# A change to a kernel

A Trainium2 kernel in Tile for eight cores. Each change is traced through the code before it is run; then its result is given, and at the end why.

## The inputs

From the reference program:

~~~python
D_MODEL = 2048
BATCH = 1
SEQ = 128
DEPTH = 1
DEC_BATCH = 1
DEC_SEQ = 256
PAST_LEN = 128
GRID_W = 64
GLA_HEADS = 4
GLA_DK = 128
GLA_DV = 256
GLA_KEY_WIDTH = GLA_HEADS * GLA_DK
GLA_VAL_WIDTH = GLA_HEADS * GLA_DV
GLA_RANK = 16
GLA_TAU = 16.0
FOURIER_GROUPS = 4
FOURIER_GROUP_DIM = 256
FOURIER_WIDTH = FOURIER_GROUPS * FOURIER_GROUP_DIM
IN_COLS = 2 * GLA_KEY_WIDTH + 2 * GLA_VAL_WIDTH + 2 * GLA_RANK + FOURIER_WIDTH
FFN_HIDDEN = ((8 * D_MODEL + 3 * 256 - 1) // (3 * 256)) * 256
N_MOD = 6
EPS = 1e-6
kernel_name = "hybrid_gla_fnet_diffusion_step"
_drawn_inputs = setup_float32
def setup_float32(seed: int = 0) -> dict:
    key = jax.random.key(0)
    ks = jax.random.split(key, 32)
    f32 = jnp.float32
    nrm = lambda i, shape, s: (jax.random.normal(ks[i], shape, f32) * s)
    gain = lambda i, shape: 1.0 + 0.05 * jax.random.normal(ks[i], shape, f32)
    st_shape = (DEC_BATCH, DEPTH, GLA_HEADS, GLA_DK, GLA_DV)
    return {
        'x_prompt': nrm(0, (BATCH, SEQ, D_MODEL), 1.0),
        'x_sample': nrm(1, (DEC_BATCH, DEC_SEQ, D_MODEL), 1.0),
        'state_gla_fwd': nrm(2, st_shape, 1.0),
        'state_gla_bwd': nrm(3, st_shape, 1.0),
        'c': nrm(4, (DEC_BATCH, D_MODEL), 1.0),
        'c_ctx': nrm(5, (D_MODEL,), 1.0),
        'w_ada': nrm(6, (DEPTH, D_MODEL, N_MOD * D_MODEL), D_MODEL ** -0.5),
        'b_ada': nrm(7, (DEPTH, N_MOD * D_MODEL), 0.02),
        'norm_pre_mix': gain(8, (DEPTH, D_MODEL)),
        'norm_post_mix': gain(9, (DEPTH, D_MODEL)),
        'norm_pre_ffn': gain(10, (DEPTH, D_MODEL)),
        'norm_post_ffn': gain(11, (DEPTH, D_MODEL)),
        'w_in': nrm(12, (DEPTH, D_MODEL, IN_COLS), D_MODEL ** -0.5),
        'w_a2_fwd': nrm(13, (DEPTH, GLA_RANK, GLA_KEY_WIDTH), GLA_RANK ** -0.5),
        'b_a_fwd': nrm(14, (DEPTH, GLA_KEY_WIDTH), 0.1),
        'w_a2_bwd': nrm(15, (DEPTH, GLA_RANK, GLA_KEY_WIDTH), GLA_RANK ** -0.5),
        'b_a_bwd': nrm(16, (DEPTH, GLA_KEY_WIDTH), 0.1),
        'gla_out_norm': gain(17, (DEPTH, GLA_HEADS, GLA_DV)),
        'w_br_gla': nrm(18, (DEPTH, GLA_VAL_WIDTH, D_MODEL), GLA_VAL_WIDTH ** -0.5),
        'w_br_four': nrm(19, (DEPTH, FOURIER_WIDTH, D_MODEL), FOURIER_WIDTH ** -0.5),
        'w_gate': nrm(20, (DEPTH, D_MODEL, 2 * D_MODEL), D_MODEL ** -0.5),
        'b_gate': nrm(21, (DEPTH, 2 * D_MODEL), 0.02),
        'w_out': nrm(22, (DEPTH, D_MODEL, D_MODEL), D_MODEL ** -0.5),
        'w_ffn_gate': nrm(23, (DEPTH, D_MODEL, FFN_HIDDEN), D_MODEL ** -0.5),
        'w_ffn_up': nrm(24, (DEPTH, D_MODEL, FFN_HIDDEN), D_MODEL ** -0.5),
        'w_ffn_down': nrm(25, (DEPTH, FFN_HIDDEN, D_MODEL), FFN_HIDDEN ** -0.5),
    }
def setup_float32(seed=0):
    import zlib
    import numpy as np
    out = dict(_drawn_inputs(seed))
    spreads = {}
    factors = {'state_gla_fwd': 6.813, 'state_gla_bwd': 6.951, 'gla_out_norm': 3.031, 'b_gate': 8.0}
    for name, (base, spread) in spreads.items():
        noise = np.random.default_rng([zlib.crc32(name.encode()), seed]).standard_normal(out[name].shape)
        drawn = base * np.exp(spread * noise) if base else spread * noise
        out[name] = __import__('jax').numpy.asarray(drawn.astype(out[name].dtype))
    for name, factor in factors.items():
        out[name] = (out[name] * factor).astype(out[name].dtype)
    return out
def setup_inputs():
    return {k: jnp.asarray(v).astype(jnp.bfloat16) for k, v in setup_float32(0).items()}
~~~

## The kernel

This version passes the check below. Parts that the changes do not touch are left out, as marked.

~~~python
import contextlib
import numpy as np
import ml_dtypes
import concourse.bass as bass
from concourse import mybir
from concourse.kernels.custom_comms.operand import DstId, remote_transfer
from concourse.kernels.custom_comms.subchip_allgather import plan
from concourse.libnrt import PhysicalAddress
BF = mybir.dt.bfloat16
F32 = mybir.dt.float32
I32 = mybir.dt.int32
ACT = mybir.ActivationFunctionType
ALU = mybir.AluOpType
AX = ("core_a", "core_b", "hbm")
GROUPS = [list(range(8))]
D = 2048
KT = 16
T = 384
STREAMS = 6
EPS = 1e-6
def input_shard_spec():
    return {
        "w_br_gla": (None, None, AX),
        "w_br_four": (None, None, AX),
        "w_out": (None, AX, None),
        "w_ffn_gate": (None, None, AX),
        "w_ffn_up": (None, None, AX),
        "w_ffn_down": (None, AX, None),
    }
def _bf(a):
    return np.ascontiguousarray(a, dtype=np.float32).astype(ml_dtypes.bfloat16)
def _chunk_matrices():
    j = np.arange(128)[:, None]
    i = np.arange(128)[None, :]
    same = (j // 64) == (i // 64)
    mf = same & (j <= i)
    mb = same & (j >= i)
    rf = same & (j > i)
    rb = same & (j < i)
    return np.concatenate([mf, rf, mb, rb], axis=1).astype(np.float32)
def _dft(n, scale):
    k = np.arange(n)
    ang = 2.0 * np.pi * ((k[:, None] * k[None, :]) % n) / n
    return np.cos(ang) * scale, np.sin(ang) * scale
def kernel(tc, ins, outs):
    nc = tc.nc
# ... lines 47 to 58 left out
    with ectx, tc.manual_schedule(engines={mybir.EngineType.PE}):
        def mkpool(name, bufs=1, **kw):
            return ectx.enter_context(tc.tile_pool(name=name, bufs=bufs, **kw))
# ... lines 62 to 65 left out
        def ps():
            return pp.tile([128, 512], F32, name="bank", tag="bank")
        def psb():
            return pp.tile([128, 1024], BF, name="bankb", tag="bank")
        window = []
        WINDOW = 4
        def small(out, in_):
            return nc.sync.dma_start(out=out, in_=in_)
        def load(out, in_):
            ins_ = nc.sync.dma_start(out=out, in_=in_)
            if len(window) >= WINDOW:
                tc.add_manual_dep(
                    ins_.ins, window[-WINDOW].ins.name,
                    mybir.DependencyInfo(mybir.DependencyClass.Sync, mybir.DependencyReason.DATA), reason="load window")
            window.append(ins_)
        cnd = cpool.tile([44, 128], BF, name="cnd")
        vec = cpool.tile([69, 128], BF, name="vec")
        ident = cpool.tile([128, 128], BF, name="ident_sb")
        xo = wpool.tile([48, D], BF, name="xo", tag="foE")
        wlr = cpool.tile([128, KT, 32], BF, name="wlr")
# ... lines 86 to 92 left out
        half = pid % 2
        ppid = nc.gpsimd.partition_id()
        apid = nc.scalar.partition_id()
        vhead2 = nc.vector.partition_id() // 2 * 2
# ... lines 97 to 103 left out
        for i, n in enumerate(("norm_pre_mix", "norm_post_mix", "norm_pre_ffn", "norm_post_ffn")):
            nc.gpsimd.dma_start(out=vec[16 * i : 16 * i + 16], in_=ins[n][0].rearrange("(k f) -> k f", f=128))
        nc.gpsimd.dma_start(
            out=vec[64:68],
            in_=ins["b_gate"][0].rearrange("(s r) -> s r", s=2)[:, bass.ds(ppid * 256, 256)].rearrange("s (t f) -> s t f", f=128),
        )
        nc.gpsimd.dma_start(out=vec[68:69], in_=ins["gla_out_norm"][0].flatten()[bass.ds(ppid * 128, 128)].unsqueeze(0))
        wa2 = cpool.tile([33, 2, 128], BF, name="wa2")
        nc.vector.memset(wa2[:], 0.0)
        wa2v = {0: ins["w_a2_fwd"][0], 1: ins["w_a2_bwd"][0]}
        bav = {0: ins["b_a_fwd"], 1: ins["b_a_bwd"]}
        for d in range(2):
            nc.gpsimd.dma_start(out=wa2[16 * d : 16 * d + 16, d], in_=wa2v[d][:, bass.ds(ppid // 2 * 128, 128)])
            nc.gpsimd.dma_start(out=wa2[32:33, d], in_=bav[d][:, bass.ds(ppid // 2 * 128, 128)])
        ada_v = ins["w_ada"][0].rearrange("(k p) n -> p k n", p=128)
        early = wpool.tile([128, KT * 1024], BF, name="early")
# ... lines 120 to 123 left out
        wgu = wpool.tile([128, KT * 1408], BF, name="wgu")
        gu = [wgu[:, lo * KT : hi * KT].rearrange("p (k n) -> p k n", k=KT) for lo, hi in ((0, 384), (384, 1024), (1024, 1408))]
        ada4 = wgu[:, 1024 * KT : 1280 * KT].rearrange("p (k n) -> p k n", k=KT)
        win = wpool.tile([128, 2, KT, 128], BF, name="win", tag="wbr")
        win2 = wpool.tile([128, 2, KT, 128], BF, name="win2", tag="wout")
        def ld_ada(dst, s):
            for q in range(4):
                load(dst[:, 4 * q : 4 * q + 4], ada_v[:, 4 * q : 4 * q + 4, bass.ds(pid * 256 + s * D, 256)])
        for s in range(2):
            ld_ada(ada1[:, s], s)
        QK, V, G, FO = range(4)
        in_off = {QK: head * 128 + half * 512, V: pid * 128 + 1024, G: pid * 128 + 2048, FO: pid * 128 + 3104}
        def in_w(j):
            return win[:, j] if j < G else win2[:, j - G]
        def ld_in(j, lo=0, hi=4):
            for q in range(lo, hi):
                load(in_w(j)[:, 4 * q : 4 * q + 4], win_v[:, 4 * q : 4 * q + 4, bass.ds(in_off[j], 128)])
        ld_in(QK, 0, 2)
# ... lines 142 to 147 left out
        cm = cpool.tile([128, 512], BF, name="cm_sb")
        small(cm[:], cm_d[:, :])
        dcd = cpool.tile([128, 2, 2, 128], BF, name="dcd")
        small(dcd[:].rearrange("p k s n -> p k (s n)"), cd_d[bass.ds(half * 256, 256), :].rearrange("(k p) n -> p k n", p=128))
        dcp = cpool.tile([128, 256], BF, name="dcp")
        small(dcp[:], cp_d[:, :])
        st0 = cpool.tile([128, 2, 128], BF, name="st0")
        for d, n in enumerate(("state_gla_fwd", "state_gla_bwd")):
            small(st0[:, d].unsqueeze(1), ins[n][0, 0][bass.ds(head, 1), :, bass.ds(half * 128, 128)].rearrange("o k v -> k o v"))
        dcs = cpool.tile([128, 2, 512], BF, name="dcs")
        small(dcs[:], cs_d[:, :].rearrange("(k p) n -> p k n", p=128))
        smb = cpool.tile([128, 128], BF, name="smb")
# ... lines 160 to 164 left out
        wbr = wpool.tile([128, 2, 8, 256], BF, name="wbr", tag="wbr")
        wout = wpool.tile([128, 2, D], BF, name="wout", tag="wout")
        def ld_br():
            for i, n in ((1, "w_br_four"), (0, "w_br_gla")):
                for q in range(2):
                    load(wbr[:, i, 4 * q : 4 * q + 4], ins[n][0][512 * q : 512 * q + 512].rearrange("(k p) n -> p k n", p=128))
        def ld_out():
            for k in range(2):
                for q in range(2):
                    load(wout[:, k, q * 1024 : (q + 1) * 1024], ins["w_out"][0][128 * k : 128 * k + 128, q * 1024 : (q + 1) * 1024])
        def ld_ffn(lo, hi):
            gv, uv = (ins[n][0].rearrange("(k p) n -> p k n", p=128) for n in ("w_ffn_gate", "w_ffn_up"))
            for dst, src in ((gu[0], gv[:, :, 0:384]), (gu[1][:, :, 0:320], gv[:, :, 384:704]), (gu[1][:, :, 320:640], uv[:, :, 0:320]), (gu[2], uv[:, :, 320:704]))[lo:hi]:
                for q in range(4):
                    load(dst[:, 4 * q : 4 * q + 4], src[:, 4 * q : 4 * q + 4])
        def ld_down():
            nc.gpsimd.memset(wdn[0:64, 0], 0.0)
            for k in range(6):
                p0, r0_, n = (64, 0, 64) if k == 0 else (0, 128 * k - 64, 128)
                for q in range(2):
                    load(wdn[p0 : p0 + n, k, q * 1024 : (q + 1) * 1024], ins["w_ffn_down"][0][r0_ : r0_ + n, q * 1024 : (q + 1) * 1024])
            ld_ada(ada5, 5)
        ones = cpool.tile([128, 128], BF, name="ones")
        nc.vector.memset(ones[:], 1.0 / D)
        epsc = cpool.tile([128, 1], F32, name="epsc")
        nc.vector.memset(epsc[:], EPS)
        dummy = cpool.tile([128, 8], F32, name="dummy")
        nc.vector.memset(dummy[:], 0.0)
        def warm(i, func, after):
            nc.scalar.activation(dummy[0:1, i : i + 1], after, func, scale=0.0, bias=1.0)
        def after(i, ins_):
            for w in window[i : i + WINDOW]:
                follow(w, ins_)
        def follow(late, early):
            tc.add_manual_dep(late.ins, early.ins.name,
                              mybir.DependencyInfo(mybir.DependencyClass.Sync, mybir.DependencyReason.DATA), reason="exchange first")
        mhalf = cpool.tile([128, 3], F32, name="mhalf")
        nc.vector.memset(mhalf[:], -0.5)
        def rsq_pool(out, mean, w):
            u = tpool.tile([128, 3], F32, name="pu")
            nc.vector.tensor_scalar(u[:, 0:w], mean, EPS, None, ALU.add)
            nc.gpsimd.tensor_tensor(out, u[:, 0:w], mhalf[:, 0:w], ALU.pow)
        newton = []
        def rsq_newton(out, mean, w):
            u = tpool.tile([128, 16], F32, name="nu")
            y = tpool.tile([128, 16], F32, name="ny")
            t = tpool.tile([128, 16], F32, name="nt")
# ... lines 212 to 216 left out
            for i in range(2):
                v.tensor_tensor(t, y, y, ALU.mult)
                v.scalar_tensor_tensor(t, t, -0.5, u, ALU.mult, ALU.mult)
                v.scalar_tensor_tensor(out if i == 1 else y, t, 1.5, y, ALU.add, ALU.mult)
        def rsq_act(out, mean, w):
            nc.scalar.activation(out, mean, ACT.Sqrt, bias=epsc[:])
            nc.vector.reciprocal(out, out)
        count = [0]
        def next_stream():
            count[0] += 1
            return f"s{count[0] % STREAMS}"
        def allgather(every, mine):
            stream = next_stream()
            with tc.collective(replica_groups=GROUPS, shared_outs=[every], sems=1, stream=stream) as cc:
                (r,) = cc.sems
                inc = cc.remote_dma_broadcast_einops(every, mine, remote_sem=r, repeat="R p f -> S p R f")
                cc.wait_inc(r, inc, acquire=[every])
        def pairgather(every, mine):
            same = plan(2, 0) == plan(2, 1)
            with tc.collective(replica_groups=GROUPS, shared_outs=[every], sems=2, stream=next_stream()) as cc:
                arrived, passed = cc.sems
                told = cc.remote_sem_update_broadcast(passed).ins
                for arm in tc.SwitchCoreId([mybir.EngineType.Pool], n=128 if same else 512):
                    me = plan(2, arm.node_id_4 & 1)[arm.pa.phys]
                    cc.remote_dma_fused([
                        remote_transfer(dst_ids=[DstId(rid=pa.rid, pnc=pa.pnc)], dma_engine_mask=w.engines, remote_sem=arrived.sem,
                                        src=mine, dst=every[:, me.rank])
                        for w in me.writes for pa in [PhysicalAddress.from_phys(w.dst)]])
                cc.wait_inc(arrived, 16, acquire=[every])
                cc.wait_inc(passed, told.remote_sem_inc(), acquire=[every])
        def token_rms(name, x, n, rsq, then=None):
            sq = tpool.tile([128, KT, n], BF, name=f"sq{n}", tag="sq")
            nc.scalar.activation(sq[:], x, ACT.Square)
            if then is not None:
                then()
            yield
            pq = ps()
            for k in range(KT):
                nc.tensor.matmul(pq[:, 0:n], ones[:], sq[:, k], start=(k == 0), stop=(k == KT - 1))
            r = cpool.tile([128, n], F32, name=name)
            rsq(r[:], pq[:, 0:n], n)
            return r
        def overk(ap, n):
            return ap.unsqueeze(2).to_broadcast([128, KT, n])
        def overt(r, n):
            return r[:].unsqueeze(1).to_broadcast([128, KT, n])
        def drain(gen):
            for _ in gen:
                pass
        warm(6, ACT.Tanh, dummy[0:1, 7:8])
        vps = psb()
        nc.tensor.transpose(vps[:, 0:44], cnd[:], ident[0:44, 0:44])
        sct = cpool.tile([128, 32], F32, name="sct")
        bada = cpool.tile([128, 12], F32, name="bada")
        nc.scalar.activation(sct[:], vps[:, 0:32], ACT.Tanh, scale=0.5)
        nc.vector.scalar_tensor_tensor(sct[:], sct[:], 1.0, vps[:, 0:32], ALU.add, ALU.mult)
        sc = cpool.tile([128, 2, KT], BF, name="sc")
        nc.vector.tensor_scalar(sc[:].rearrange("p c k -> p (c k)"), sct[:], 0.5, None, ALU.mult)
        nc.vector.tensor_copy(bada[:], vps[:, 32:44])
        warm(0, ACT.Sqrt, sct[0:1, 0:1])
        def mod_matmuls(pm, st0, w, step=KT):
            for k0 in range(0, KT, step):
                for t in range(2):
                    st = st0 + t
                    for k in range(k0, k0 + step):
                        nc.tensor.matmul(pm[:, st * 2 : st * 2 + 2], w[:, k, t * 128 : (t + 1) * 128], sc[:, :, k],
                                         start=(k == 0), stop=(k == KT - 1), skip_group_check=True)
        def mods(pm, n, first, name, hold=None):
            mine = cpool.tile([128, n, 2], F32, name=name + "_m")
            last = nc.vector.tensor_tensor(
                mine[:], pm[:, 0 : 2 * n].rearrange("p (s c) -> p s c", c=2),
                bada[:, first : first + n].unsqueeze(2).to_broadcast([128, n, 2]), ALU.add,
            )
            every = cpool.tile([128, 8, 2 * n], F32, name=name + "_e")
            if hold is not None:
                after(hold, last)
            allgather(every[:], mine[:].rearrange("p s c -> p (s c)"))
            return every
        pm1 = ps()
        mod_matmuls(pm1, 0, ada1[:, 0])
        xoT = cpool.tile([128, KT, 48], F32, name="xoT")
# ... lines 298 to 301 left out
        xr = cpool.tile([128, KT, 48], F32, name="xr")
        def own_norm():
            r0 = yield from token_rms("r0", xps, 48, rsq_act, lambda: nc.vector.tensor_copy(xoT[:], xps))
            yield
            nc.vector.tensor_tensor(xr[:], xoT[:], overt(r0, 48), ALU.mult)
            warm(4, ACT.Softplus, r0[0:1, 0:1])
# ... lines 308 to 314 left out
        vt = cpool.tile([128, 69], F32, name="vt")
        nc.vector.tensor_copy(vt[:], vps[:, 0:69])
        gnh = cpool.tile([128, 1], F32, name="gnh")
# ... lines 318 to 320 left out
        def part(every, s, c):
            return every[:].rearrange("p r (s t c) -> p r s t c", t=2, c=2)[:, :, s, :, c]
        def kt2(ap):
            return ap.rearrange("p (r t) -> p r t", t=2)
        N = 16
        COND = (0, 1, 1)
        s1 = cpool.tile([128, 2, KT], F32, name="s1")
# ... lines 328 to 330 left out
        for c in range(3):
            hm = cpool.tile([128, KT, N], BF, name=f"hm{c}")
            xs = xr[:, :, c * N : (c + 1) * N]
            nc.vector.tensor_tensor(xs, xs, overk(s1[:, COND[c]], N), ALU.mult)
            b1 = part(mod1, 0, COND[c]).unsqueeze(3).to_broadcast([128, 8, 2, N])
            hm_ins = nc.vector.tensor_tensor(hm[:].rearrange("p (r t) n -> p r t n", t=2), xs.rearrange("p (r t) n -> p r t n", t=2), b1, ALU.add)
            if c == 2:
                after(pause2, hm_ins)
            he = wpool.tile([128, 8, KT, N], BF, name=f"h1E{c}", tag=f"hE{c}")
# ... lines 340 to 342 left out
        ld_ada(ada1[:, 0], 2)
        def heat(n):
            hot = ps()
            for _ in range(n):
                nc.tensor.matmul(hot[:, 0:128], ident[:], ident[:])
        heat(25)
        plr = ps()
        for c in range(3):
            for k in range(KT):
                nc.tensor.matmul(plr[0:32, c * N : (c + 1) * N], wlr[:, k], hms[c][:, k], start=(k == 0), stop=(k == KT - 1))
        lrm = cpool.tile([32, 48], BF, name="lrm")
        nc.vector.tensor_copy(lrm[:], plr[0:32, 0:48])
        heat(6)
        lrE = cpool.tile([32, 8, 48], BF, name="lrE")
        allgather(lrE[:], lrm[:])
        def featmajor(he, w):
            p = ps()
            for k in range(KT):
                wk = w(k)
                nc.tensor.matmul(p[0 : wk.shape[1], 0:128], wk, he[:, :, k], start=(k == 0), stop=(k == KT - 1))
            return p
        def in_tile(j):
            return lambda k: in_w(j)[:, k]
        gctx = tc.tile_pool(name="g", bufs=1)
        gpool = gctx.__enter__()
        qk = gpool.tile([128, T], BF, name="qk")
        for c in range(3):
            p = featmajor(h1[c], in_tile(QK))
            nc.vector.tensor_copy(qk[:, c * 128 : (c + 1) * 128], p[:, 0:128])
        qkp = gpool.tile([128, 2, T], BF, name="qkp")
        pairgather(qkp[:], qk[:])
        la, vT, gT = [], [], {}
        for c in range(3):
            lrT = gpool.tile([33, 128], BF, name=f"lrT{c}")
# ... lines 377 to 380 left out
            l_ = gpool.tile([128, 256], BF, name=f"la{c}")
# ... lines 382 to 385 left out
        for c in range(3):
            vt_ = gpool.tile([128, 128], BF, name=f"vT{c}")
            p = featmajor(h1[c], in_tile(V))
            nc.vector.tensor_copy(vt_[:], p[:, 0:128])
            vT.append(vt_)
# ... lines 391 to 397 left out
        hbg = cpool.tile([128, 4], F32, name="hbg")
        nc.vector.tensor_scalar(hbg[:], vt[:, 64:68], 0.5, None, ALU.mult)
        tgate = cpool.tile([128, 4, T], BF, name="tgate")
        foE = wpool.tile([128, 2, 8, T], BF, name="foE", tag="foE")
        def dft_out(fys):
            fT = gpool.tile([128, T], BF, name="fT")
            for c0, n1 in ((0, 1), (1, 2)):
                nt = 128 * n1
                p = ps()
                for t in range(n1):
                    for s in range(2):
                        dm = dcp[:, s * 128 : (s + 1) * 128] if c0 == 0 else dcs[:, t, s * 256 : (s + 1) * 256]
                        nc.tensor.matmul(p[:, 0:nt], fys[c0 + t][:, s * 128 : (s + 1) * 128], dm, start=(t == 0 and s == 0), stop=(t == n1 - 1 and s == 1))
                nc.scalar.activation(fT[:, c0 * 128 : c0 * 128 + nt], p[:, 0:nt], ACT.Copy)
            allgather(foE[:, 1], fT[:])
        def fillers():
            fo = gpool.tile([128, T], BF, name="fo")
            for c in range(3):
                p = featmajor(h1[c], in_tile(FO))
                nc.scalar.activation(fo[:, c * 128 : (c + 1) * 128], p[:, 0:128], ACT.Copy)
                if c == 2:
                    fop = gpool.tile([128, 2, T], BF, name="fop")
                    pairgather(fop[:], fo[:])
                yield
            for c in range(3):
                gt_ = gpool.tile([128, 128], F32, name=f"gT{c}")
                p = featmajor(h1[c], in_tile(G))
                nc.vector.tensor_copy(gt_[:], p[:, 0:128])
                gT[c] = gt_
                yield
            for c in range(3):
                for n, i in enumerate((2, 0, 3, 1)):
                    if c == 0 and n == 2:
                        fys = []
                        for m in range(3):
                            y = gpool.tile([128, 256], BF, name=f"fy{m}")
                            p = ps()
                            for j in range(2):
                                nc.tensor.matmul(p[:, 0:256], fop[:, j, m * 128 : (m + 1) * 128], dcd[:, j].rearrange("p s n -> p (s n)"), start=(j == 0), stop=(j == 1))
                            (nc.vector.tensor_copy if m else nc.scalar.copy)(y[:], p[:, 0:256])
                            fys.append(y)
                    if c == 0 and n == 3:
                        dft_out(fys)
                    p = featmajor(h1[c], lambda k: wgate[:, k, i * 128 : (i + 1) * 128])
                    nc.scalar.activation(tgate[:, i, c * 128 : (c + 1) * 128], p[:, 0:128], ACT.Tanh, bias=hbg[:, i : i + 1], scale=0.5)
                    yield
        filler = fillers()
        def step(gen):
            next(gen, None)
        def fill(n=1):
            for _ in range(n):
                next(filler, None)
        TOT = [[63, 127], [0, 64]]
        sfin = cpool.tile([128, 2, 128], BF, name="sfin")
        eb, qin, kin, kout, ktok, attT, vtok = ([] for _ in range(7))
        for c in range(3):
            pt = psb()
            nc.tensor.transpose(pt[:, 0:128], vT[c][:], ident[:])
            v_ = gpool.tile([128, 128], BF, name=f"vtok{c}")
            nc.vector.tensor_copy(v_[:], pt[:, 0:128])
            vtok.append(v_)
        for c in range(3):
            pv = cums[c][:].rearrange("p (d s n) -> p d s n", d=2, s=2)
            eb.append(gpool.tile([128, 2, 128], F32, name=f"eb{c}"))
            qin.append(gpool.tile([128, 2, 128], BF, name=f"qin{c}"))
            kin.append(gpool.tile([128, 2, 128], BF, name=f"kin{c}"))
            kout.append(gpool.tile([128, 2, 128], BF, name=f"kout{c}"))
            enb = gpool.tile([128, 2, 128], F32, name=f"enb{c}", tag=f"enb{c % 2}")
            eto = gpool.tile([128, 2, 128], F32, name=f"eto{c}", tag=f"eto{c % 2}")
# ... lines 467 to 472 left out
            nc.vector.tensor_tensor(kin[c][:], enb[:], kb, ALU.mult)
            nc.gpsimd.tensor_tensor(kout[c][:], eto[:], kb, ALU.mult)
        fill(2)
        for c in range(3):
            kt_ = gpool.tile([128, 2, 128], BF, name=f"ktok{c}")
            at_ = gpool.tile([128, 2, 128], BF, name=f"attT{c}")
# ... lines 479 to 487 left out
            attT.append(at_)
            fill(1)
        cmb = cpool.tile([128, 3, 2, KT], F32, name="cmb")
        mod2, h_last = [], []
        def mid_mods():
# ... lines 493 to 495 left out
            for c in range(2):
                nc.vector.tensor_tensor(kt2(cmb[:, 0, c]), part(mod_g, 0, c), kt2(g_pm), ALU.mult)
            yield
            pm = ps()
# ... lines 500 to 504 left out
            for c in range(2):
                nc.vector.scalar_tensor_tensor(kt2(cmb[:, 1, c]), part(mod2[0], 1, c), 1.0, kt2(g_pf), ALU.add, ALU.mult)
            yield
        mm = mid_mods()
        ops = []
        for c in range(3):
# ... lines 511 to 514 left out
        stf = {}
        stb = {(q, d): (st0[:, d] if q else None) for q in range(2) for d in range(2)}
        done = [0] * 3
        need = (2, 4, 4)
        sso = cpool.tile([128, 3], F32, name="sso")
        def square(c):
            jk = tpool.tile([128, 128], BF, name="jk", tag="t1")
            nc.scalar.activation(jk[:], ops[c][:, 0:128], ACT.Square, scale=1.0 / 16, accum_out=sso[:, c : c + 1])
        for rd in range(4):
            for q, d in ((1, 0), (1, 1), (0, 0), (0, 1)):
                nch = (2, 4)[q]
                if rd >= nch:
                    continue
                ci = rd if d == 0 else nch - 1 - rd
                c = q + ci // 2
                o = (ci % 2) * 64
                sb_ = stb[q, d]
                last = rd == nch - 1
                if not (last and q):
                    kv = ps()
                    nc.tensor.matmul(kv[:, 0:128], ktok[c][o : o + 64, d], vtok[c][o : o + 64])
                if sb_ is not None:
                    done[c] += 1
                    nc.tensor.matmul(ops[c][o : o + 64, 0:128], qin[c][:, d, o : o + 64], sb_, start=False, stop=(done[c] == need[c]), skip_group_check=True)
# ... lines 539 to 547 left out
                nf = gpool.tile([128, 128], F32, name=f"stf{q}{d}{rd % 2}")
                nb = gpool.tile([128, 128], BF, name=f"stb{q}{d}{rd % 2}")
                if sb_ is None:
                    nc.vector.tensor_copy(nf[:], kv[:, 0:128])
                    nc.scalar.activation(nb[:], kv[:, 0:128], ACT.Copy)
                else:
                    prev = stf[q, d][:] if (q, d) in stf else sb_
                    nc.vector.scalar_tensor_tensor(nb[:], prev, dec, kv[:, 0:128], ALU.mult, ALU.add)
                    if rd + 2 < nch or not q:
                        nc.vector.scalar_tensor_tensor(nf[:], prev, dec, kv[:, 0:128], ALU.mult, ALU.add)
                stf[q, d] = nf
                stb[q, d] = nb[:]
            if rd < 3:
                fill(1)
        ssE = cpool.tile([128, 8, 3], F32, name="ssE")
        allgather(ssE[:], sso[:])
        ss2 = cpool.tile([128, 3], F32, name="ss2")
        nc.vector.tensor_tensor(ss2[:], ssE[:, bass.ds(vhead2, 1)].squeeze(1), ssE[:, bass.ds(vhead2 + 1, 1)].squeeze(1), ALU.add)
        ro = cpool.tile([128, 3], F32, name="ro")
        rsq_newton(ro[:], ss2[:], 3)
        tg, og = [], []
        for c in range(3):
            og.append(gpool.tile([128, 128], BF, name=f"og{c}"))
# ... lines 571 to 577 left out
        ld_ffn(0, 3)
        fill(4)
        for c in range(3):
            t_ = gpool.tile([128, 128], F32, name=f"tg{c}")
# ... lines 582 to 584 left out
        oT = gpool.tile([128, T], BF, name="oT")
# ... lines 586 to 591 left out
        allgather(foE[:, 0], oT[:])
        step(mm)
        fill(3)
        gctx.__exit__(None, None, None)
        lpool = mkpool("l", reuse_waits="tile")
        flip = [0]
        def evac(out, in_, scale, share):
            flip[0] += 1
            if flip[0] % share == 0:
                return nc.vector.tensor_scalar(out, in_, scale, None, ALU.mult)
            return nc.scalar.activation(out, in_, ACT.Copy, scale=scale)
        last_evac = []
        def behind(ins_, first):
            tc.add_manual_dep(ins_.ins, first.ins.name,
                              mybir.DependencyInfo(mybir.DependencyClass.NoSync, mybir.DependencyReason.DATA), reason="order")
        def partial_exchange(name, c, lhs, rhs_list, scale, hold=None, hooks={}):
            rows = name == "f"
            snd = wpool.tile([128, 8, KT, N], BF, name=f"snd{name}{c}", tag=f"snd{c}")
            halves = rows and c == 2
            order = "p (b s n a) -> p s b n a" if halves else "p (s b n a) -> p s b n a"
            sview = snd[:].rearrange("p s k n -> p (s k n)").rearrange(order, s=8, b=2, a=8)
            rcv = wpool.tile([128, 8, KT, N], BF, name=f"rcv{name}{c}", tag=f"rcv{c}")
            for g in range(4):
                p = ps()
                p2 = ps() if g == 3 else None
                for j in range(4):
                    ot = g * 4 + j
                    pj = p2[:, (j - 2) * 128 : (j - 1) * 128] if g == 3 and j > 1 else p[:, j * 128 : (j + 1) * 128]
                    if rows:
                        ot = 2 * (ot % 8) + ot // 8
                    for i, (p0, p1, rh) in enumerate(rhs_list):
                        nc.tensor.matmul(pj, lhs[p0:p1, i, ot * 128 : (ot + 1) * 128], rh,
                                         start=(i == 0), stop=(i == len(rhs_list) - 1))
                pv = p[:].rearrange("p (o s n) -> p o s n", o=4, s=8)
                a0 = g % 2 * 4
                sv = (sview[:, :, g // 2, :, a0 : a0 + 4].rearrange("p s n o -> p o s n") if rows
                      else snd[:, :, g * 4 : (g + 1) * 4].rearrange("p s o n -> p o s n"))
                if g == 3:
                    nc.scalar.activation(sv[:, 0:2], pv[:, 0:2], ACT.Copy, scale=scale)
                    last = nc.vector.tensor_scalar(sv[:, 2:4], p2[:, 0:256].rearrange("p (o s n) -> p o s n", o=2, s=8), scale, None, ALU.mult)
                    if name == "m" and c == 2:
                        behind(last, h_last[0])
                else:
                    evac(sv, pv, scale, 99 if name == "m" else 2)
                if halves and g % 2:
                    b = g // 2
                    hs, hr = (x[:].rearrange("p s k n -> p (s k n)").rearrange("p (b s f) -> p b s f", b=2, s=8)[:, b] for x in (snd, rcv))
                    with tc.collective(replica_groups=GROUPS, shared_outs=[hr], sems=1, stream=next_stream()) as cc:
                        (r,) = cc.sems
                        inc = cc.remote_dma_broadcast_einops(hr, hs, remote_sem=r, rearrange="R p S f -> S p R f")
                        cc.wait_inc(r, inc, acquire=[hr])
                for h in hooks.get(g, ()):
                    step(h)
            last_evac[:] = [last]
            if halves:
                return rcv
            if hold is not None:
                after(hold, last)
            with tc.collective(replica_groups=GROUPS, shared_outs=[rcv[:]], sems=1, stream=next_stream()) as cc:
                (r,) = cc.sems
                inc = cc.remote_dma_broadcast_einops(
                    rcv[:].rearrange("p r a b -> p r (a b)"), snd[:].rearrange("p r a b -> p r (a b)"), remote_sem=r, rearrange="R p S f -> S p R f")
                cc.wait_inc(r, inc, acquire=[rcv[:]])
            return rcv
        def add_parts(rcv):
            p = ps()
            for r in range(8):
                nc.tensor.matmul(p[:, 0:256], ident[:], rcv[:, r].rearrange("p a b -> p (a b)"), start=(r == 0), stop=(r == 7))
            return p[:, 0:256].rearrange("p (k n) -> p k n", k=KT)
        def end_mods():
            pm = ps()
            mod_matmuls(pm, 0, ada5)
            mod3 = mods(pm, 2, 10, "mod3")
            for c in range(2):
                nc.vector.tensor_tensor(kt2(cmb[:, 2, c]), part(mod3, 0, c), kt2(g_po), ALU.mult)
            yield
            cb = lpool.tile([128, 2, 2, N, 8], BF, name="cb")
            for c in range(2):
                nc.vector.tensor_copy(cb[:, c], cmb[:, 2, c].rearrange("p (a b) -> p b a", b=2).unsqueeze(2).to_broadcast([128, 2, N, 8]))
            yield
            pt = psb()
            for c in range(2):
                to_rows(pt[:, c * 256 : (c + 1) * 256], cb[:, c])
            nc.scalar.activation(cmbT[:].rearrange("p a b -> p (a b)"), pt[:, 0:512], ACT.Copy)
            nc.vector.tensor_copy(smf[:], smb[:])
            yield
        cmbT = lpool.tile([128, 2, 256], F32, name="cmbT")
        smf = lpool.tile([128, 128], F32, name="smf")
        x1b, x1T = {}, {}
        def to_rows(out, in_):
            for b in range(2):
                nc.tensor.transpose(out[:, b * 128 : (b + 1) * 128], in_[:, b].rearrange("p n a -> p (n a)"), ident[:])
        def x1_rows(c):
            pt = psb()
            to_rows(pt, x1b[c])
            x1T[c] = lpool.tile([128, 256], BF, name=f"x1T{c}")
            nc.vector.tensor_copy(x1T[c][:], pt[:, 0:256])
            yield
        def states_out():
            sfE = wpool.tile([128, 8, 256], BF, name="sfE", tag="foE")
            sf2 = lpool.tile([128, 256], BF, name="sf2")
            follow(nc.scalar.activation(sf2[:], sfin[:].rearrange("p a b -> p (a b)"), ACT.Copy), last_evac[0])
            allgather(sfE[:], sf2[:])
            for d, o_ in enumerate((out_sf, out_sb)):
                for b in range(2):
                    nc.sync.dma_start(
                        out=o_[0, 0].rearrange("h k (b v) -> b k h v", b=2)[b],
                        in_=sfE[:].rearrange("p (h b) (d v) -> p h b d v", b=2, d=2)[:, :, b, d])
        def merge(c, hooks={}, hold=None):
            mg = lpool.tile([128, 2, 128], BF, name=f"mg{c}")
            tsl = slice(c * 128, (c + 1) * 128)
            for ct in range(2):
                csl = slice(ct * 128, (ct + 1) * 128)
                pf = ps()
                for r in range(8):
                    nc.tensor.matmul(pf[:, 0:128], wbr[:, 1, r, csl], foE[:, 1, r, tsl], start=(r == 0), stop=(r == 7))
                tb = tpool.tile([128, 128], F32, name="tb", tag="t1")
                nc.vector.scalar_tensor_tensor(tb[:], tgate[:, 2 + ct, tsl], 1.0, pf[:, 0:128], ALU.add, ALU.mult)
                po = ps()
                for r in range(8):
                    nc.tensor.matmul(po[:, 0:128], wbr[:, 0, r, csl], foE[:, 0, r, tsl], start=(r == 0), stop=(r == 7))
                ta = tpool.tile([128, 128], F32, name="ta", tag="t2")
                nc.vector.scalar_tensor_tensor(ta[:], tgate[:, ct, tsl], 1.0, po[:, 0:128], ALU.add, ALU.mult)
                nc.vector.tensor_tensor(mg[:, ct], ta[:], tb[:], ALU.add)
                for g in hooks.get(ct, ()):
                    step(g)
            return partial_exchange("m", c, wout, [(0, 128, mg[:, ct]) for ct in range(2)], 0.5, hold)
        mrcv, h2 = {}, {}
        def mid_chain(c):
            co = COND[c]
            m = add_parts(mrcv[c])
            xx = lpool.tile([128, KT, N], F32, name=f"x1{c}")
            r1 = yield from token_rms(f"r1{c}", m, N, rsq_newton,
                                      lambda: nc.vector.tensor_tensor(xx[:], m, overk(cmb[:, 0, co], N), ALU.mult))
            nc.vector.tensor_tensor(xx[:], xx[:], overt(r1, N), ALU.mult)
            if c == 1:
                behind(newton[0], h_last[0])
            nc.vector.tensor_tensor(xx[:], xx[:], xoT[:, :, c * N : (c + 1) * N], ALU.add)
            hx = lpool.tile([128, KT, N], F32, name=f"hx{c}")
            r2 = yield from token_rms(f"r2{c}", xx[:], N, rsq_newton,
                                      lambda: nc.vector.tensor_tensor(hx[:], xx[:], overk(cmb[:, 1, co], N), ALU.mult))
            nc.vector.tensor_tensor(hx[:], hx[:], overt(r2, N), ALU.mult)
            hm = lpool.tile([128, KT, N], BF, name=f"h2m{c}")
            b2 = part(mod2[0], 0, co).unsqueeze(3).to_broadcast([128, 8, 2, N])
            h_ins = nc.vector.tensor_tensor(hm[:].rearrange("p (r t) n -> p r t n", t=2), hx[:].rearrange("p (r t) n -> p r t n", t=2), b2, ALU.add)
            h_last.append(h_ins)
            if c == 0:
                after(hold_m + 8, h_ins)
            he = wpool.tile([128, 8, KT, N], BF, name=f"h2E{c}", tag=f"hE{c}")
            allgather(he[:].rearrange("p r k n -> p r (k n)"), hm[:].rearrange("p k n -> p (k n)"))
            x1b[c] = lpool.tile([128, 2, N, 8], BF, name=f"x1b{c}", tag=f"x1b{c}")
            nc.scalar.activation(x1b[c][:], xx[:].rearrange("p (a b) n -> p b n a", b=2), ACT.Copy)
            h2[c] = he
            if c == 2:
                warm(1, ACT.Silu, r2[0:1, 0:1])
        frcv = {}
        acs = {}
        def up(c, hooks):
            sg = lpool.tile([128, 6, 128], F32, name="sg")
            ac = lpool.tile([128, 6, 128], BF, name=f"act{c}")
            nc.gpsimd.memset(ac[0:64, 0], 0.0)
            for j in range(11):
                g, lo = (0, j) if j < 3 else (1, j - 3) if j < 8 else (2, j - 8)
                p = featmajor(h2[c], lambda k: gu[g][:, k, lo * 128 : (lo + 1) * 128])
                if j <= 5:
                    nc.scalar.activation(sg[64:128, j], p[0:64, 0:128], ACT.Silu)
                if j < 5:
                    nc.scalar.activation(sg[0:64, j + 1], p[64:128, 0:128], ACT.Silu)
                elif j == 5:
                    nc.vector.tensor_tensor(ac[64:128, 0], sg[64:128, 0], p[64:128, 0:128], ALU.mult)
                else:
                    nc.vector.tensor_tensor(ac[:, j - 5], sg[:, j - 5], p[:, 0:128], ALU.mult)
                for g in hooks.get(j, ()):
                    step(g)
            if c == 2:
                warm(5, ACT.Sqrt, ac[0:1, 5, 0:1])
            acs[c] = ac
        def down(c, hooks={}):
            frcv[c] = partial_exchange("f", c, wdn, [(0, 128, acs[c][:, i]) for i in range(6)], 1.0, hooks=hooks)
        def end_chain(c):
            co = COND[c]
            ff = ps()
            parts = frcv[c][:].rearrange("p r k n -> p r (k n)")
            if c < 1:
                fs = lpool.tile([128, 256], BF, name="fs", tag=f"x1b{c}")
                with nc.allow_low_precision("the sum is rounded once, like its parts"):
                    nc.vector.tensor_reduce(fs[:], parts.rearrange("p r x -> p x r"), mybir.AxisListType.X, ALU.add)
                yield
            for b in range(2):
                bs = slice(b * 128, (b + 1) * 128)
                for r in range(1 if c < 1 else 8):
                    nc.tensor.matmul(ff[:, bs], fs[:, bs] if c < 1 else parts[:, r, bs], ident[:], start=(r == 0), stop=(c < 1 or r == 7))
            jk = tpool.tile([128, 256], BF, name="jk2", tag="t1")
            ss = lpool.tile([128, 1], F32, name=f"ss{c}")
            nc.scalar.activation(jk[:], ff[:, 0:256], ACT.Square, accum_out=ss[:])
            y = lpool.tile([128, 256], F32, name=f"y{c}")
            nc.vector.tensor_tensor(y[:], ff[:, 0:256], cmbT[:, co], ALU.mult)
            yield
            pq = ps()
            nc.tensor.matmul(pq[:, 0:1], smf[:], ss[:])
            r3 = lpool.tile([128, 1], F32, name=f"r3{c}")
            rsq_pool(r3[:], pq[:, 0:1], 1)
            yt = lpool.tile([128, 256], BF, name=f"yt{c}")
            nc.vector.scalar_tensor_tensor(yt[:], y[:], r3[:], x1T[c][:], ALU.mult, ALU.add)
            yE = wpool.tile([128, 8, 256], BF, name=f"yE{c}", tag=f"rcv{c}")
            allgather(yE[:], yt[:])
            o_ = out_p[0] if c == 0 else out_s[0][128 * (c - 1) : 128 * c]
            nc.sync.dma_start(out=o_.rearrange("(r i) (a f) -> (i a) r f", i=N, a=8), in_=yE[:])
        def end_last():
            parts = frcv[2][:].rearrange("p r k n -> p (r k n)").rearrange("p (b r f) -> p b r f", b=2, r=8)
            ss = lpool.tile([128, 2], F32, name="ss2e")
            y = lpool.tile([128, 256], F32, name="y2")
            for b in range(2):
                bs = slice(b * 128, (b + 1) * 128)
                ff = ps()
                for r in range(8):
                    nc.tensor.matmul(ff[:, 0:128], parts[:, b, r], ident[:], start=(r == 0), stop=(r == 7))
                jk = tpool.tile([128, 128], BF, name="jk3", tag="t1")
                nc.scalar.activation(jk[:], ff[:, 0:128], ACT.Square, accum_out=ss[:, b : b + 1])
                nc.vector.tensor_tensor(y[:, bs], ff[:, 0:128], cmbT[:, COND[2], bs], ALU.mult)
                yield
            pq = ps()
            for b in range(2):
                nc.tensor.matmul(pq[:, 0:1], smf[:], ss[:, b : b + 1], start=(b == 0), stop=(b == 1))
            r3 = lpool.tile([128, 1], F32, name="r32")
            rsq_act(r3[:], pq[:, 0:1], 1)
            yt = lpool.tile([128, 256], BF, name="yt2")
            nc.vector.scalar_tensor_tensor(yt[:], y[:], r3[:], x1T[2][:], ALU.mult, ALU.add)
            yE = wpool.tile([128, 8, 256], BF, name="yE2", tag="rcv1")
            for i in range(2):
                hs = slice(64 * i, 64 * i + 64)
                allgather(yE[hs], yt[hs])
                o_ = out_s[0][128:256].rearrange("(r i) (a f) -> (i a) r f", i=N, a=8)[hs]
                (nc.sync, nc.scalar)[i].dma_start(out=o_, in_=yE[hs])
        ch = [mid_chain(c) for c in range(3)]
        mrcv[0] = merge(0, {1: [filler]}, hold_m - 3)
        mrcv[1] = merge(1, {1: [filler]})
        step(mm)
        step(ch[0])
        step(mm)
        step(ch[0])
        fill(1)
        step(ch[1])
        mrcv[2] = merge(2, {0: [ch[0], filler], 1: [ch[1]]})
        ld_down()
        heat(36)
        up(0, {1: [ch[1]], 5: [ch[2]], 7: [ch[2]], 10: [ch[2]]})
        e = [end_chain(0), end_chain(1), end_last()]
        em = end_mods()
        xr_ = [x1_rows(c) for c in range(3)]
        up(1, {2: [xr_[0]], 5: [xr_[1]], 9: [em]})
        down(0, {2: [em]})
        down(1, {1: [em], 3: [e[0]]})
        states_out()
        up(2, {0: [xr_[2]], 3: [e[0]], 5: [e[1]], 6: [e[0]], 8: [e[1]]})
        down(2)
        step(e[2])
        heat(24)
        drain(e[2])
~~~

## The check

Each version is built for the chip and then run in the instruction-level simulator with its race detector on. The run must end, and the outputs must be finite and agree with the reference within bounds. A version can fail by a data race, a semaphore race, a deadlock, NaN or inf, wrong values, a read of memory that it has not written, or a refusal by the build. The simulator fills memory that was never written with NaN and refuses most reads of bytes that still belong to an earlier tile. Tile gives a tile its slot at its first write; tiles of one tag take their slots in the order in which the code first writes them, while other ready work may be reordered; a deadlock over slots is found when the kernel is built.

## Change 1, to the kernel above

~~~diff
--- before.py
+++ after.py
@@ -697,7 +697,7 @@
                     nc.sync.dma_start(
                         out=o_[0, 0].rearrange("h k (b v) -> b k h v", b=2)[b],
                         in_=sfE[:].rearrange("p (h b) (d v) -> p h b d v", b=2, d=2)[:, :, b, d])
-        def merge(c, hooks={}, hold=None):
+        def merge(c, hooks={}, hold=None, out_hooks={}):
             mg = lpool.tile([128, 2, 128], BF, name=f"mg{c}")
             tsl = slice(c * 128, (c + 1) * 128)
             for ct in range(2):
@@ -715,7 +715,7 @@
                 nc.vector.tensor_tensor(mg[:, ct], ta[:], tb[:], ALU.add)
                 for g in hooks.get(ct, ()):
                     step(g)
-            return partial_exchange("m", c, wout, [(0, 128, mg[:, ct]) for ct in range(2)], 0.5, hold)
+            return partial_exchange("m", c, wout, [(0, 128, mg[:, ct]) for ct in range(2)], 0.5, hold, out_hooks)
         mrcv, h2 = {}, {}
         def mid_chain(c):
             co = COND[c]
@@ -746,13 +746,16 @@
                 warm(1, ACT.Silu, r2[0:1, 0:1])
         frcv = {}
         acs = {}
-        def up(c, hooks):
-            sg = lpool.tile([128, 6, 128], F32, name="sg")
-            ac = lpool.tile([128, 6, 128], BF, name=f"act{c}")
-            nc.gpsimd.memset(ac[0:64, 0], 0.0)
-            for j in range(11):
-                g, lo = (0, j) if j < 3 else (1, j - 3) if j < 8 else (2, j - 8)
-                p = featmajor(h2[c], lambda k: gu[g][:, k, lo * 128 : (lo + 1) * 128])
+        sgs = {}
+        def up(c, lo, hi, hooks={}):
+            if lo == 0:
+                sgs[c] = lpool.tile([128, 6, 128], F32, name=f"sg{c}", tag=f"sg{c % 2}")
+                acs[c] = lpool.tile([128, 6, 128], BF, name=f"act{c}")
+                nc.gpsimd.memset(acs[c][0:64, 0], 0.0)
+            sg, ac = sgs[c], acs[c]
+            for j in range(lo, hi):
+                g, at = (0, j) if j < 3 else (1, j - 3) if j < 8 else (2, j - 8)
+                p = featmajor(h2[c], lambda k: gu[g][:, k, at * 128 : (at + 1) * 128])
                 if j <= 5:
                     nc.scalar.activation(sg[64:128, j], p[0:64, 0:128], ACT.Silu)
                 if j < 5:
@@ -765,7 +768,6 @@
                     step(g)
             if c == 2:
                 warm(5, ACT.Sqrt, ac[0:1, 5, 0:1])
-            acs[c] = ac
         def down(c, hooks={}):
             frcv[c] = partial_exchange("f", c, wdn, [(0, 128, acs[c][:, i]) for i in range(6)], 1.0, hooks=hooks)
         def end_chain(c):
@@ -825,25 +827,26 @@
                 (nc.sync, nc.scalar)[i].dma_start(out=o_, in_=yE[hs])
         ch = [mid_chain(c) for c in range(3)]
         mrcv[0] = merge(0, {1: [filler]}, hold_m - 3)
-        mrcv[1] = merge(1, {1: [filler]})
-        step(mm)
+        mrcv[1] = merge(1, {1: [filler]}, out_hooks={1: [ch[0]]})
         step(ch[0])
         step(mm)
+        step(mm)
+        fill(1)
         step(ch[0])
-        fill(1)
         step(ch[1])
-        mrcv[2] = merge(2, {0: [ch[0], filler], 1: [ch[1]]})
+        mrcv[2] = merge(2, {0: [filler], 1: [ch[1]]})
         ld_down()
-        heat(36)
-        up(0, {1: [ch[1]], 5: [ch[2]], 7: [ch[2]], 10: [ch[2]]})
         e = [end_chain(0), end_chain(1), end_last()]
         em = end_mods()
         xr_ = [x1_rows(c) for c in range(3)]
-        up(1, {2: [xr_[0]], 5: [xr_[1]], 9: [em]})
-        down(0, {2: [em]})
-        down(1, {1: [em], 3: [e[0]]})
+        up(0, 0, 8, {0: [ch[1]], 3: [ch[2]], 5: [ch[2]], 7: [ch[2]]})
+        up(1, 0, 8, {2: [xr_[0]], 5: [xr_[1]]})
+        up(0, 8, 11)
+        up(1, 8, 11)
+        down(0, {3: [em]})
+        down(1, {1: [em], 2: [em], 3: [e[0]]})
         states_out()
-        up(2, {0: [xr_[2]], 3: [e[0]], 5: [e[1]], 6: [e[0]], 8: [e[1]]})
+        up(2, 0, 11, {0: [xr_[2]], 3: [e[0]], 5: [e[1]], 6: [e[0]], 8: [e[1]]})
         down(2)
         step(e[2])
         heat(24)
~~~

### Trace

1. The diff, in its order.
 - `merge` gains `out_hooks` and passes it as the `hooks` of `partial_exchange`.
 - `up(c, hooks)` becomes `up(c, lo, hi, hooks)`. `sg` becomes `sg{c}` with tags `sg0`/`sg1`, and `acs[c]` is made when `lo == 0`. The block index `lo` is renamed `at`.
 - The tail `acs[c] = ac` goes.
 - The main sequence: `ch[0]`'s first step moves into merge 1's output loop. Both `step(mm)` calls move below the next `step(ch[0])`. `fill(1)` moves up, the third `ch[0]` step leaves merge 2, and `heat(36)` goes.
 - The up calls of 0 and 1 are interleaved, and `em`'s three steps move later.

2. Plumbing of `out_hooks`. `partial_exchange(name, c, lhs, rhs_list, scale, hold=None, hooks={})` receives `"m", c, wout, [...], 0.5, hold, out_hooks`, so positions match. In merge 1, after g=0 nothing runs. After g=1 `evac(sv, pv, ...)` has already been written, then `step(ch[0])` runs. `mrcv[0]` was assigned by the line before, so `add_parts(mrcv[0])` finds its key. Its PSUM tile `m` is read by the Square and by `then` before the yield, so no bank stays in use across the yield by this chain.

3. Segments of `mid_chain`. `token_rms` has one yield, placed after `then()`. So:
 - Segment 1: `add_parts`, `xx`, Square, and `xx = m * cmb[:, 0, co]`.
 - Segment 2: r1, scaling, adding `xoT`, Square, and then `hx[:] = xx[:] * overk(cmb[:, 1, co], N)`.
 - Segment 3: r2, `hm` with `mod2[0]`, `h_last.append`, the allgather, `h2[c] = he`.
 The read of `cmb[:, 1]` therefore belongs to segment 2, not 3.

4. Order of those segments against `mm`. Before: `mm` (after `allgather(foE[:, 0], oT[:])`), merge 0, merge 1, `mm`, ch0 seg 1, `mm`, ch0 seg 2. After: `mm`, merge 0, merge 1 with ch0 seg 1 inside, ch0 seg 2, `mm`, `mm`, `fill(1)`, ch0 seg 3. Three printed `mm` steps preceded segment 2; now one does. Question: is `cmb[:, 1]` written by that one?

5. `mid_mods` is partly left out (493 to 495 and 500 to 504). What is printed: the write of `cmb[:, 0, c]`, a `yield`, `pm = ps()`, hidden lines, the write of `cmb[:, 1, c]` from `part(mod2[0], 1, c)`, a `yield`. The printed yield after `cmb[:, 0]` means the first `next` cannot pass beyond it. So the single printed step before merge 0 ends at the latest after `cmb[:, 0]`. The `cmb[:, 1]` writes need at least a second `next`. In the printed sequence the second and third are the two `step(mm)` lines, and both now stand after `step(ch[0])` for segment 2. An unseen earlier step cannot be excluded from the gaps, but with one the old later steps would have had less to do. On the printed lines, the read at segment 2 comes before the write.

6. Could the tracker reorder this into correctness? Tile derives RAW/WAR/WAW from accesses in the traced order. A read traced before a write is an anti-dependency: the later write is held behind the read. So `hx` reads first on every schedule, and `cmb[:, 1]` is filled afterwards.

7. What those bytes hold. `cmb = cpool.tile([128, 3, 2, KT], F32)` is written in parts: index 0, 1 and 2 separately. The first write, to index 0, gives the tile its slot, so the tile exists when segment 2 is traced and the builder is not shown a tile without any write. Index 1 is untouched. `cpool` tiles have own names, and `cmb` shares its name with no printed tile, so the bytes are most likely fresh: NaN in the simulator. No data race arises, since Tile holds the later write behind the read. For c=0, `co = 0`, so `cmb[:, 1, 0]`, 16 words per partition, is NaN, and all of `hx0` becomes NaN. `hx * r2 + b2` keeps it, `hm` goes out by allgather to `h2E0`, then through `up(0)`, `down(0)` and `end_chain(0)` to `out_p`.

8. `cmb[:, 0]` in segment 1: by step 5 it is written by the first printed step if 493 to 495 hold no yield. That part is unseen and is not decided here.

9. The other chains. ch1 seg 1 follows the two `mm` steps; seg 2 is at merge 2's ct=1; seg 3 at `up(0)` j=0, before `up(1)` reads `h2[1]`. ch2 takes j=3, 5, 7, after `mrcv[2]` is set, and `up(2)` comes last. `h_last[0]` is appended in ch0 seg 3, before merge 2's `behind(last, h_last[0])` and before ch1 seg 2's `behind(newton[0], ...)`. These close in order. `newton` is filled in left-out lines.

10. Fillers: the printed counts are 2+3+3+4+3 = 15 before merge 0, then one in merge 0, one in merge 1, and `fill(1)`: 18 = 3+3+12 yields, so every `tgate` tile is traced before merge 2 reads its c=2 columns.

11. The split `up`. `sgs[0]` and `sgs[1]` take tags `sg0` and `sg1`, both live across 8..11; `sgs[2]` returns to `sg0` at `up(2)`, after `up(0, 8, 11)` has made the last read. j=8..10 use `sg[:, 3..5]`, written at j=2..5 in the first part, and `ac[:, 3..5]`. Gate and up operands stay one SBUF and one PSUM input, which is legal on Vector. Growth is 6·128·4 = 3072 bytes; the total cannot be formed from printed lines.

12. `em` has three yields and three steps: down 0 g=3, down 1 g=1 and g=2. `cmbT` is written by the third, ahead of `end_chain(0)` segment 2 at `up(2)` j=3. `ld_down()` with `ada5` precedes. `xr_[0]` and `xr_[1]` find `x1b[0]`, `x1b[1]`. `fs` reuses tag `x1b0` at down 1 g=3, after `x1_rows(0)` at `up(1)` j=2.

13. Removing `heat(36)` drops matmuls into a scratch bank that nothing reads; no wait leaves with it.

14. Weighing. The one serious finding is the early read of `cmb[:, 1]` in ch0 segment 2, fixed by trace order and not a matter of schedule. It is a read of never-written bytes, which the simulator does not refuse but answers with NaN, so the forecast is NaN in `hx0` and onward. The remaining doubt is the left-out part of `mid_mods` and any unseen `step(mm)`.

Verdict before the run: it produces NaN or inf (chance of passing: 10 in 100).

### Result

The version read memory that it had not written, or went out of bounds.

~~~text
concourse.bass_interp.WorkerFailure: Worker process crashed during simulation: 1 (exit code 1), 2 (exit code 1), 3 (exit code 1), 4 (exit code 1), 5 (exit code 1), 6 (exit code 1), 8 (exit code 1)
Worker 1 raised RuntimeError: Attempt to read data for sbuf tensor cmb_1051 (id: 94) accessed memory that's uninitialized
(The other workers' errors are in this exception's `raised`, and on stderr.)
~~~

## Trying a fix

Step 5 found it: `cmb_1051` in the message is `cmb`, and the read without a write is that of `cmb[:, 1, co]` in `mid_chain(0)`. The repair puts both late `step(mm)` calls before that segment; the hook inside merge 1 can stay.

~~~diff
--- before.py
+++ after.py
@@ -829,7 +829,7 @@
         mrcv[0] = merge(0, {1: [filler]}, hold_m - 3)
         mrcv[1] = merge(1, {1: [filler]}, out_hooks={1: [ch[0]]})
-        step(ch[0])
         step(mm)
         step(mm)
+        step(ch[0])
         fill(1)
         step(ch[0])
~~~

All three printed `mm` steps now precede the read of `cmb[:, 1]`, as before the change, and the moves of `ch[0]`, the split `up` and the removal of `heat(36)` stay. The first segment, now in merge 1, has only one `mm` step before it; the left-out lines of `mid_mods` are likely just the three that make `mod_g`, without a yield, so `cmb[:, 0]` is written. Later faults, hidden so far, are the remaining risk. Chance of passing: 82 in 100.

The patched version passed the check.

The run confirms that both late `mm` steps ahead of `ch[0]`'s second segment end the fault; the patched version was not run on a chip. This cures it. The forecast guessed at left-out lines of `mid_mods`; the pass shows only that `cmb[:, 0]` is written in time. Given up is `ch[0]`'s second segment running ahead of `mm`. The two steps could also be hooks in merge 1 (not tried).

## Why change 1 failed

The deciding rule is that Tile derives dependencies from the accesses in the order in which the Python code traces them, so that order decides which write a read sees: a write traced later can only queue behind the read. The message gives the tensor, not the slice. The repair points to the slice: it leaves the `cmb[:, 0]` read in merge 1 and puts only the `cmb[:, 1]` read behind both late `step(mm)` lines. In the passing kernel three printed `mm` steps preceded segment 2, which protected it.

A chip would be harmed too: `hx` would be scaled by whatever bytes lay in SBUF, giving wrong values (not run).

The trace in hindsight. The mechanism was found, but the end foreseen was wrong: NaN reaching the outputs, where the simulator stopped at the read. Steps 3 to 5 decided it. Step 7 is false where it says "all of `hx0` becomes NaN"; the run ended at the `cmb` access and nothing flowed on. Step 14 is false: "which the simulator does not refuse but answers with NaN"; the run raised an error at the read. Step 5 left open an unseen earlier `step(mm)`; the failing run and the pass of the patched version together settle that none had filled the slice. Step 8 left `cmb[:, 0]` open; the patched version keeps that read inside merge 1, ahead of both late `mm` steps, and passes, so the slice is written in time. Steps 5 and 8 rested on left-out lines.

To carry over. When generator steps are reordered, list for each segment the slices it reads and the segment of the other generator that writes them, and count the steps taken before it. A slice of a tile can be unwritten although another slice of that tile already is.
